# Spacing of the deferred scale-and-transpose steps between the mixing half and the work that follows it

A Trainium2 kernel in Tile, reviewed for correctness before it was run.

## The reference

~~~python
import math
import jax, jax.numpy as jnp
from jax import lax
import numpy as np
D_MODEL = 1024
BATCH = 1
SEQ = 2048
DEPTH = 1
HG_HEADS = 4
HG_KDIM = 128
HG_VDIM = 128
HG_WIDTH = HG_HEADS * HG_KDIM
CHUNK = 32
LRU_WIDTH = 512
LRU_BLOCKS = 8
LRU_BLOCK_DIM = LRU_WIDTH // LRU_BLOCKS
CONV_WIDTH = 4
LRU_C = 8.0
D_MIX = HG_WIDTH + LRU_WIDTH
D_IN = 4 * HG_WIDTH + 2 * LRU_WIDTH
D_FF = -(-8 * D_MODEL // (3 * 256)) * 256
EPS = 1e-6
kernel_name = 'hybrid_hgrn2_rglru_parallel_heads'
def rms_norm(x, w):
    xf = x.astype(jnp.float32)
    y = xf * lax.rsqrt(jnp.mean(xf * xf, axis=-1, keepdims=True) + EPS)
    return (y * w.astype(jnp.float32)).astype(x.dtype)
def hgrn2_mix(q, f_logit, i, g, lb, norm_w):
    B, S, _ = q.shape
    out_dtype = q.dtype
    qf = jax.nn.silu(q.astype(jnp.float32))
    f = lb + (1.0 - lb) * jax.nn.sigmoid(f_logit.astype(jnp.float32))
    log_f = jnp.log(f)
    k = 1.0 - f
    v = i.astype(jnp.float32)
    n_chunks = S // CHUNK
    def to_chunks(t, d):
        return t.reshape(B, n_chunks, CHUNK, HG_HEADS, d).transpose(1, 0, 3, 2, 4)
    qc, kc, gc, vc = to_chunks(qf, HG_KDIM), to_chunks(k, HG_KDIM), to_chunks(log_f, HG_KDIM), to_chunks(v, HG_VDIM)
    causal = jnp.tril(jnp.ones((CHUNK, CHUNK), dtype=bool))
    def step(state, xs):
        q_, k_, lg, v_ = xs
        b = jnp.cumsum(lg, axis=-2)
        b_last = b[..., -1:, :]
        q_dec = q_ * jnp.exp(b)
        k_dec = k_ * jnp.exp(-b)
        scores = jnp.where(causal, jnp.einsum('bhtk,bhsk->bhts', q_dec, k_dec), 0.0)
        o = jnp.einsum('bhts,bhsv->bhtv', scores, v_) + jnp.einsum('bhtk,bhkv->bhtv', q_dec, state)
        k_state = k_ * jnp.exp(b_last - b)
        new_state = jnp.exp(b_last)[..., 0, :, None] * state + jnp.einsum('bhsk,bhsv->bhkv', k_state, v_)
        return new_state, o
    state0 = jnp.zeros((B, HG_HEADS, HG_KDIM, HG_VDIM), jnp.float32)
    _, o = lax.scan(step, state0, (qc, kc, gc, vc))
    o = o.transpose(1, 0, 3, 2, 4).reshape(B, S, HG_HEADS, HG_VDIM)
    o = o * lax.rsqrt(jnp.mean(o * o, axis=-1, keepdims=True) + EPS) * norm_w.astype(jnp.float32)
    o = o * jax.nn.silu(g.astype(jnp.float32).reshape(B, S, HG_HEADS, HG_VDIM))
    return o.reshape(B, S, HG_WIDTH).astype(out_dtype)
def rglru_mix(xb, gate_b, conv_w, conv_b, wa, ba, wx, bx, a_param):
    B, S, W = xb.shape
    out_dtype = xb.dtype
    x_pad = jnp.pad(xb, ((0, 0), (CONV_WIDTH - 1, 0), (0, 0)))
    xc = conv_b + sum(x_pad[:, tap:tap + S] * conv_w[tap] for tap in range(CONV_WIDTH))
    xc = xc.astype(jnp.float32)
    xblk = xc.reshape(B, S, LRU_BLOCKS, LRU_BLOCK_DIM)
    r = jax.nn.sigmoid(jnp.einsum('bsnd,nde->bsne', xblk, wa.astype(jnp.float32)).reshape(B, S, W) + ba)
    ig = jax.nn.sigmoid(jnp.einsum('bsnd,nde->bsne', xblk, wx.astype(jnp.float32)).reshape(B, S, W) + bx)
    log_a = -LRU_C * r * jax.nn.softplus(-a_param.astype(jnp.float32))
    a = jnp.exp(log_a)
    b_in = jnp.sqrt(-jnp.expm1(2.0 * log_a)) * (ig * xc)
    def combine(lhs, rhs):
        a1, b1 = lhs
        a2, b2 = rhs
        return a1 * a2, a2 * b1 + b2
    _, h = lax.associative_scan(combine, (a, b_in), axis=1)
    y = h * jax.nn.gelu(gate_b.astype(jnp.float32), approximate=True)
    return y.astype(out_dtype)
def setup_inputs(seed: int = 0) -> dict:
    key = jax.random.key(seed)
    ks = jax.random.split(key, 20)
    f32 = jnp.float32
    nrm = lambda k, shape, scale: (jax.random.normal(k, shape, f32) * scale)
    s_lru = jax.random.uniform(ks[12], (DEPTH, LRU_WIDTH), f32, 0.9, 0.999) ** (1.0 / LRU_C)
    return {
        'x': nrm(ks[0], (BATCH, SEQ, D_MODEL), 1.0),
        'mix_norm_w': 1.0 + nrm(ks[1], (DEPTH, D_MODEL), 0.02),
        'w_in': nrm(ks[2], (DEPTH, D_MODEL, D_IN), D_MODEL ** -0.5),
        'hg_lb': nrm(ks[3], (DEPTH + 1, HG_WIDTH), 0.5),
        'hg_norm_w': 1.0 + nrm(ks[4], (DEPTH, HG_VDIM), 0.02),
        'conv_w': nrm(ks[5], (DEPTH, CONV_WIDTH, LRU_WIDTH), CONV_WIDTH ** -0.5),
        'conv_b': nrm(ks[6], (DEPTH, LRU_WIDTH), 0.02),
        'lru_wa': nrm(ks[7], (DEPTH, LRU_BLOCKS, LRU_BLOCK_DIM, LRU_BLOCK_DIM), LRU_BLOCK_DIM ** -0.5),
        'lru_ba': nrm(ks[8], (DEPTH, LRU_WIDTH), 0.02),
        'lru_wx': nrm(ks[9], (DEPTH, LRU_BLOCKS, LRU_BLOCK_DIM, LRU_BLOCK_DIM), LRU_BLOCK_DIM ** -0.5),
        'lru_bx': nrm(ks[10], (DEPTH, LRU_WIDTH), 0.02),
        'lru_a': jnp.log(s_lru) - jnp.log1p(-s_lru),
        'w_out': nrm(ks[11], (DEPTH, D_MIX, D_MODEL), D_MIX ** -0.5),
        'ffn_norm_w': 1.0 + nrm(ks[13], (DEPTH, D_MODEL), 0.02),
        'w_gate_up': nrm(ks[14], (DEPTH, D_MODEL, 2 * D_FF), D_MODEL ** -0.5),
        'w_down': nrm(ks[15], (DEPTH, D_FF, D_MODEL), D_FF ** -0.5),
        'final_norm_w': 1.0 + nrm(ks[16], (D_MODEL,), 0.02),
    }
def reference(x, mix_norm_w, w_in, hg_lb, hg_norm_w, conv_w, conv_b, lru_wa, lru_ba,
              lru_wx, lru_bx, lru_a, w_out, ffn_norm_w, w_gate_up, w_down, final_norm_w):
    lb_all = jnp.cumsum(jax.nn.softmax(hg_lb.astype(jnp.float32), axis=0), axis=0)
    h = x
    for l in range(DEPTH):
        xn = rms_norm(h, mix_norm_w[l])
        proj = jnp.einsum('bsd,de->bse', xn, w_in[l])
        q, f_logit, i_v, g, lru_x, lru_gate = jnp.split(
            proj, [HG_WIDTH, 2 * HG_WIDTH, 3 * HG_WIDTH, 4 * HG_WIDTH, 4 * HG_WIDTH + LRU_WIDTH], axis=-1)
        o_hg = hgrn2_mix(q, f_logit, i_v, g, lb_all[l], hg_norm_w[l])
        o_lru = rglru_mix(lru_x, lru_gate, conv_w[l], conv_b[l], lru_wa[l], lru_ba[l],
                          lru_wx[l], lru_bx[l], lru_a[l])
        mixed = jnp.concatenate([o_hg, o_lru], axis=-1)
        h = h + jnp.einsum('bse,ed->bsd', mixed, w_out[l])
        hn = rms_norm(h, ffn_norm_w[l])
        gate, up = jnp.split(jnp.einsum('bsd,df->bsf', hn, w_gate_up[l]), 2, axis=-1)
        h = h + jnp.einsum('bsf,fd->bsd', jax.nn.silu(gate) * up, w_down[l])
    return rms_norm(h, final_norm_w)
_drawn_inputs = setup_inputs
def setup_inputs(seed=0):
    import zlib
    import numpy as np
    out = dict(_drawn_inputs(seed))
    spreads = {}
    factors = {'mix_norm_w': 3.557,
     'hg_norm_w': 6.789,
     'lru_ba': 29.469,
     'lru_bx': 26.912,
     'ffn_norm_w': 11.897,
     'final_norm_w': 8.159,
     'conv_b': 3.298}
    for name, (base, spread) in spreads.items():
        noise = np.random.default_rng([zlib.crc32(name.encode()), seed]).standard_normal(out[name].shape)
        drawn = base * np.exp(spread * noise) if base else spread * noise
        out[name] = __import__('jax').numpy.asarray(drawn.astype(out[name].dtype))
    for name, factor in factors.items():
        out[name] = (out[name] * factor).astype(out[name].dtype)
    return out
~~~

## The kernel before

This version passed the check below.

Parts that the change does not touch are left out, as marked.

~~~python
from contextlib import ExitStack
import concourse.bass as bass
import concourse.tile as tile
from concourse import mybir
from concourse._compat import with_exitstack
from concourse.masks import make_identity
F32 = mybir.dt.float32
F32R = mybir.dt.float32r
AF = mybir.ActivationFunctionType
ALU = mybir.AluOpType
P = 128
SEQ = 2048
D = 1024
KT = D // P
HEADS = 4
NU = 4
DFF = 2816
NF = DFF // P
EPS = 1e-6
T = 1024
CW = 512
NC = T // CW
TPC = CW // P
NTT = T // P
SUB = 32
NPAIR = NF // 2
C_LB0, C_LB1, C_CONVW, C_CONVB, C_BA, C_BX, C_A, C_NW, C_HN = 0, 4, 8, 24, 28, 32, 36, 40, 48
N_COLS = 49
@with_exitstack
def hybrid_layer(ctx: ExitStack, tc: tile.TileContext, x, x_t, norm_w, cols, w_in, gate_w, w_out, w_gu, w_down, out):
    nc = tc.nc
    const = ctx.enter_context(tc.tile_pool(name="const", bufs=1))
    sb = ctx.enter_context(tc.tile_pool(name="sb", bufs=1))
    small = ctx.enter_context(tc.tile_pool(name="small", bufs=2))
    psp = ctx.enter_context(tc.tile_pool(name="ps", bufs=4, space=bass.MemoryType.PSUM))
    dram = ctx.enter_context(tc.tile_pool(name="dram", bufs=1, space=bass.MemoryType.DRAM))
    def f(t):
        return t.bitcast(F32)
    def page(nm, dt=F32):
        return sb.tile([P, CW], dt, tag="pg", name=nm, bufs=16)
    def xin(nm):
        return sb.tile([P, CW], F32, tag="xin", name=nm, bufs=4)
    def block(nm, dt=F32R):
        return sb.tile([P, 4, CW], dt, tag="bt", name=nm, bufs=14)
    def wslot(nm, shape=(P, D)):
        return sb.tile(list(shape), F32R, tag="w", name=nm, bufs=9)
    def rawt(nm, shape=(P, D)):
        return sb.tile(list(shape), F32, tag="raw", name=nm, bufs=3)
    def late(nm):
        return sb.tile([P, CW], F32, tag="late", name=nm, bufs=5)
    def bank(nm):
        return psp.tile([P, CW], F32, tag="mm", name=nm)
    def aux(nm):
        return psp.tile([P, CW], F32, tag="aux", name=nm)
    ident = const.tile([P, P], F32, name="ident")
    make_identity(nc, ident)
    mask = const.tile([P, CW], mybir.dt.bfloat16, name="mask")
    nc.gpsimd.memset(mask, 1.0)
    nc.gpsimd.memset(mask.rearrange("p (n s) -> p n s", s=SUB)[:, :, 0:1], 0.0)
    keep = const.tile([P, SUB], mybir.dt.uint8, name="keep")
    tri = sb.tile([P, CW], F32, tag="pg", name="tri", bufs=16)
# ... lines 62 to 68 left out
    for i in range(2):
        s = const.tile([P, TPC, P], F32, name=f"sct{i}")
        nc.gpsimd.memset(s, 0.0)
        sc_t.append(s)
    carry = const.tile([P, 2, HEADS, P], F32, name="carry")
    nc.gpsimd.memset(carry[:, 0], 0.0)
    hist = const.tile([P, NU, 3], F32, name="hist")
    nc.gpsimd.memset(hist, 0.0)
    hst = const.tile([P, NU], F32, name="hst")
    nc.gpsimd.memset(hst, 0.0)
    v = nc.vector
    ones = const.tile([P, 1], F32, name="ones")
    nc.gpsimd.memset(ones, 1.0)
    tinies = const.tile([P, 17, 4], F32, name="tinies")
# ... lines 83 to 88 left out
    par = const.tile([P, N_COLS], F32, name="par")
    def parameters():
# ... lines 91 to 107 left out
        v.tensor_scalar(out=omlb, in0=lb, scalar1=-1.0, scalar2=1.0, op0=ALU.mult, op1=ALU.add)
        v.tensor_scalar(out=nomlb, in0=omlb, scalar1=-1.0, scalar2=None, op0=ALU.mult)
        za = par[:, C_A : C_A + 4]
        zabs, ze, zs, zs2, zp, zr, msp, nmsp = (tiny() for _ in range(8))
        v.tensor_scalar(out=zr, in0=za, scalar1=-1.0, scalar2=None, op0=ALU.mult)
        v.tensor_tensor(out=zabs, in0=za, in1=zr, op=ALU.max)
        nc.scalar.activation(out=ze, in_=zabs, func=AF.Exp, scale=-1.0)
        v.tensor_scalar(out=zr, in0=ze, scalar1=2.0, scalar2=None, op0=ALU.add)
        v.reciprocal(out=zr, in_=zr)
        v.tensor_tensor(out=zs, in0=ze, in1=zr, op=ALU.mult)
        v.tensor_tensor(out=zs2, in0=zs, in1=zs, op=ALU.mult)
        v.tensor_scalar(out=zp, in0=zs2, scalar1=1.0 / 15.0, scalar2=None, op0=ALU.mult)
        for c in (13.0, 11.0, 9.0, 7.0, 5.0, 3.0):
            v.scalar_tensor_tensor(out=zp, in0=zp, scalar=1.0 / c, in1=zs2, op0=ALU.add, op1=ALU.mult)
        v.scalar_tensor_tensor(out=zp, in0=zp, scalar=1.0, in1=zs, op0=ALU.add, op1=ALU.mult)
        v.tensor_scalar(out=zr, in0=za, scalar1=-1.0, scalar2=0.0, op0=ALU.mult, op1=ALU.max)
        v.scalar_tensor_tensor(out=zr, in0=zp, scalar=2.0, in1=zr, op0=ALU.mult, op1=ALU.add)
        v.tensor_scalar(out=msp, in0=zr, scalar1=8.0, scalar2=None, op0=ALU.mult)
        v.tensor_scalar(out=nmsp, in0=zr, scalar1=-8.0, scalar2=None, op0=ALU.mult)
        return lb, omlb, nomlb, msp, nmsp, gwh, gwl
    class Stream:
# ... lines 129 to 162 left out
    def rstd_of(parts, nm):
        ss = small.tile([P, 4], F32, tag="ss", name="ss_" + nm, bufs=6)
# ... lines 165 to 170 left out
        return rs
    def split(dst, src, scale=None):
        if scale is None:
            nc.scalar.copy(out=dst[0], in_=src)
            v.tensor_tensor(out=dst[1], in0=src, in1=f(dst[0]), op=ALU.subtract)
# ... lines 176 to 182 left out
    def transposed(tt, n, src, nm):
# ... lines 184 to 186 left out
        return ps.rearrange("p (k t) -> p k t", t=P)
    def transpose_in(dst, tt, n, src, nm, scale=None):
        split([dst[s][n][:, :, tt * P : (tt + 1) * P] for s in range(2)], transposed(tt, n, src, nm), scale)
    def feat_mm(w, xt, nm):
# ... lines 191 to 210 left out
    def hg_pre(h, psq, psf, nm):
# ... lines 212 to 234 left out
        eB = small.tile([P, TPC, 4], F32, tag="eB", name="eB" + nm)
        v.tensor_copy(out=eB, in_=eb.rearrange("p (n j s) -> p n j s", j=4, s=SUB)[:, :, :, SUB - 1])
        G = small.tile([P, TPC, 4], F32, tag="G", name="G" + nm)
# ... lines 238 to 244 left out
        QI, W = page("QI" + nm), page("W" + nm)
        qv, ev, nv, iv, wv = q5(sq), q5(eb), q5(nx), q5(QI), q5(W)
        X, Y, A, B = 0, 1, 0, 1
# ... lines 248 to 267 left out
    def hg_mid(h, c, st, vt, nm):
# ... lines 269 to 297 left out
        S = late("S" + nm)
# ... lines 299 to 304 left out
    def hg_post(h, st, vt, nm):
# ... lines 306 to 312 left out
        ss = small.tile([P, TPC], F32, tag="oss", name="oss" + nm)
        jk = late("ojk" + nm)
        for n in range(TPC):
            ns = slice(n * P, (n + 1) * P)
            nc.scalar.activation(out=jk[:, ns], in_=po[:, ns], func=AF.Square, scale=float(P) ** -0.5, accum_out=ss[:, n : n + 1])
        v.tensor_scalar(out=ss, in0=ss, scalar1=EPS, scalar2=None, op0=ALU.add)
        nc.gpsimd.tensor_tensor(out=ss, in0=ss, in1=mhalf, op=ALU.pow)
        v.tensor_tensor(
            out=vt[:, :, hs], in0=po.rearrange("p (n e) -> p n e", e=P), in1=ss.unsqueeze(2).broadcast_to([P, TPC, P]), op=ALU.mult
        )
    def lru_pre(u, psx, psg, nm):
        xp = sb.tile([P, CW + 4], F32, tag="pg", name="xp" + nm, bufs=16)
# ... lines 325 to 384 left out
    def norm_steps(half, c):
        o = half * T + c * CW
        box = {}
        def stat(tt):
# ... lines 389 to 393 left out
            ts = slice(tt * P, (tt + 1) * P)
            nc.gpsimd.tensor_scalar(out=dg[:, ts], in0=ident, scalar1=rs, scalar2=None, op0=ALU.mult)
            nc.tensor.matmul(pbc[:, ts], lhsT=ones.broadcast_to([P, P]), rhs=dg[:, ts], start=True, stop=True)
        def apply(k):
# ... lines 398 to 404 left out
            split([part(box["xn"], s, k) for s in range(2)], p)
        return box, [lambda tt=tt: stat(tt) for tt in range(TPC)], [lambda k=k: apply(k) for k in range(KT)]
    def tt_(out, a, b, op, e=None):
        (e or v).tensor_tensor(out=out, in0=a, in1=b, op=op)
    LET = dict(p1="a", p2="b", p3="c", p4="d", p5="e", p6="f", p7="g")
    ADD, SUB_, MUL = ALU.add, ALU.subtract, ALU.mult
    def acts(src, nm, direct):
# ... lines 412 to 455 left out
        def rest(i):
            name = ("p3", "p4")[i]
            ops[name] = [block(f"act_{LET[name]}{s}_{nm}") for s in range(2)]
            for k in range(4):
                put(name, k, held[k][i])
        steps = [lambda: load(0)]
        for k in range(4):
            steps.append(lambda k=k: (one(k), load(k + 1) if k < 3 else None))
            steps.append(lambda k=k: two(k))
        if direct:
            return ops, steps, []
        return ops, [[lambda k=k: early(k) for k in range(4)], steps], [lambda: rest(0), lambda: rest(1)]
    ORDER = ("p1", "p5", "p6", "p7", "p2", "p3", "p4")
    class Sums:
        def __init__(self, src, nm):
            self.src, self.nm, self.op, self.raw, self.done = src, nm, {}, [None, None], set()
        def load(self, i):
            r = rawt(f"raw{i}_{self.nm}", (P, 2, CW))
            nc.sync.dma_start(out=r, in_=self.src[:, :, i * CW : (i + 1) * CW].rearrange("u p k -> p u k"))
            self.raw[i] = r
        def make(self, i):
            (a11, a21), (a12, a22) = ([r[:, u, :] for u in range(2)] if r is not None else (None, None) for r in self.raw)
            nm, name = self.nm, ORDER[i]
            if name == "p1":
# ... lines 480 to 519 left out
    def ffn_up(half, bops, between=()):
        between = list(between)
        q0 = half * 2 * NPAIR
        for q in range(q0, q0 + 2 * NPAIR):
# ... lines 524 to 530 left out
            for i, name in enumerate(ORDER):
# ... lines 532 to 568 left out
                else:
# ... lines 570 to 573 left out
                    else:
                        tt_(u2, u2, sg21, MUL)
                        store(half, j, a11, u2, a21, a22)
                if nxt is not None and not end:
                    nxt.make(i)
                    nxt.done.add(i)
                if between:
                    between.pop(0)()
                if nn is not None and i in (0, 4) and quads[q + 2][0] == half:
                    nn.load(i // 4)
            made.pop(q)
# ... lines 585 to 648 left out
    DORDER = ("p1", "p2", "p6", "p5", "p3", "p7", "p4")
    class Group:
        def __init__(self, half, j0, n):
            self.half, self.j0, self.n, self.nm = half, j0, n, f"{half}_{j0}"
            self.a, self.w, self.b, self.raws, self.t2 = {}, {}, None, {}, None
        def load(self):
            wv = w_down[2 * self.j0 : 2 * (self.j0 + self.n)].rearrange("(g u) p (n w) -> u n p g w", u=2, n=2)
# ... lines 656 to 670 left out
        def make(self, i, part):
# ... lines 672 to 685 left out
            if part == 1:
                d, x, y = {
                    "p1": (b[0, 0], b[0, 1], b[0, 0]),
                    "p6": (b[0, 1], b[1, 1], b[0, 1]),
                    "p5": (b[1, 0], b[1, 0], self.t2),
                }.get(name, (None, None, None))
                if d is not None:
                    tt_(d[:, 0:n, :], x[:, 0:n, :], y[:, 0:n, :], SUB_)
    def down_quads(half, groups, hp, last):
        groups = [Group(half, j0, n) for j0, n in groups]
        seq = [(g, i) for g in groups for i in range(7)]
        def fetch(s):
            if s < len(seq):
                seq[s][0].fetch(seq[s][1])
        def make(s, part):
            if s < len(seq):
                seq[s][0].make(seq[s][1], part)
        u2 = {}
        groups[0].load()
        fetch(0)
        for q in range(4):
            make(0, q)
        fetch(1)
        for s, (gr, i) in enumerate(seq):
            name, nm = DORDER[i], gr.nm
            end = gr is groups[-1]
            if name in ("p1", "p5"):
                ma = [bank(f"pda{name[1]}_{tt}_{nm}") for tt in range(TPC)]
            elif name in ("p6", "p7"):
                mb = [aux(f"pdb{name[1]}_{tt}_{nm}") for tt in range(TPC)]
            ps_ = mb if name in ("p6", "p7", "p4") else ma
            a, w = gr.a.pop(name), gr.w.pop(name)
            first = name in ("p1", "p6", "p5", "p7")
            for tt in range(TPC):
                tsl = slice(tt * P, (tt + 1) * P)
                ps = ps_[tt]
                for q in range(gr.n):
                    ahi, alo = (a[q // 2][z][:, q % 2, tsl] for z in range(2))
                    whi, wlo = (w[z][:, q, :] for z in range(2))
                    for n, (x, y) in enumerate(((ahi, whi), (ahi, wlo), (alo, whi))):
                        nc.tensor.matmul(
                            ps, lhsT=x, rhs=y, start=first and q + n == 0, stop=q == gr.n - 1 and n == 2, skip_group_check=not first
                        )
                h00, h01 = hp[tt]
                h10, h11 = hp[TPC + tt]
                if name == "p1":
                    if tt not in u2:
                        u2[tt] = xin(f"u2_{tt}_{nm}")
                        nc.scalar.copy(out=u2[tt], in_=ps)
                    else:
                        tt_(u2[tt], u2[tt], ps, ADD)
                elif name == "p2":
                    tt_(h00, h00, ps, ADD)
                elif name == "p6":
                    tt_(u2[tt], u2[tt], ps, ADD)
                    if end:
                        for p in (h01, h10, h11):
                            tt_(p, p, u2[tt], ADD)
                elif name == "p5":
                    tt_(h11, h11, ps, ADD)
                elif name == "p3":
                    tt_(h01, h01, ps, ADD)
                    if end and last:
                        finish(half, tt, hp[tt])
                elif name == "p7":
                    tt_(h11, h11, ps, ADD)
                else:
                    tt_(h10, h10, ps, ADD)
                    if end and last:
                        finish(half, TPC + tt, hp[TPC + tt])
                make(s + 1, tt)
                if tt == 1:
                    fetch(s + 2)
            if name == "p5" and not end:
                groups[groups.index(gr) + 1].load()
    h_d = [[[dram.tile([P, CW], F32, name=f"h{i}_{g}_{n}") for n in range(2)] for g in range(NTT)] for i in range(2)]
    hn_d = [[dram.tile([4, P, T], F32, name=f"hn{i}_{n}") for n in range(2)] for i in range(2)]
    PLAIN = [(0, j) for j in range(8, NPAIR)]
    a_d = {0: {2 * j + u: [dram.tile([P, CW], F32, name=f"a{2 * j + u}_{c}") for c in range(2)] for _, j in PLAIN for u in range(2)}}
    ao_d = [{name: dram.tile([NPAIR, P, CW], F32, name=f"ao{i}_{name}") for name in ORDER} for i in range(2)]
    bops = {}
    for half in range(2):
        t0 = half * T
        if half == 0:
            xt = [norm_first()]
            ws.ahead(4)
            nb, stats, applies = norm_steps(0, 1)
            for f_ in stats:
                f_()
            later = []
            lb, omlb, nomlb, msp, nmsp, gwh, gwl = parameters()
        for c in range(NC):
            if c == 1 and half == 0:
                for f_ in applies:
                    f_()
                xt.append(nb["xn"])
            xn = xt[c]
            if c == 0:
                wv = ws.take(4)
                vts = []
            vt = block(f"v{half}_{c}", F32)
            vts.append(vt)
            for tt in range(TPC):
                ps = tok_mm(wv, xn, tt, f"pv{half}_{c}_{tt}")
                nc.scalar.copy(out=vt[:, tt, :], in_=ps)
                if later:
                    later.pop(0)()
        ys = [block(f"y{half}_{c}", F32) for c in range(NC)]
        pend = []
        def run_pending():
            for p in pend:
                p.pop(0)()
            pend[:] = [p for p in pend if p]
        for s in range(8):
            i = s // 2
            ws.ahead(2)
            wa, wb = ws.take(2)
            ws.ahead(2)
            for c in range(NC):
                nm = f"{half}_{s}_{c}"
                pa = feat_mm(wa, xt[c], "pa" + nm)
                run_pending()
                pb = feat_mm(wb, xt[c], "pb" + nm)
                if s % 2 == 0:
                    st = hg_pre(i, pa, pb, nm)
                    nxt = [
                        lambda i=i, st=st, c=c, nm=nm: hg_mid(i, c, st, vts[c], nm),
                        lambda i=i, st=st, c=c, nm=nm: hg_post(i, st, vts[c], nm),
                    ]
                else:
                    r = lru_pre(i, pa, pb, nm)
                    nxt = [lambda i=i, r=r, c=c, nm=nm: lru_post(i, *r, ys[c], nm)]
                pend.append(nxt)
        wg = ws.take(4)
        mixes = []
        for c in range(NC):
            for tt in range(TPC):
                ps = tok_mm(wg, xt[c], tt, f"pg{half}_{c}_{tt}")
                run_pending()
                sg = page(f"sg{half}_{c}_{tt}")
                nc.scalar.activation(out=sg, in_=ps, func=AF.Silu)
                v.tensor_tensor(out=vts[c][:, tt, :], in0=vts[c][:, tt, :], in1=sg, op=ALU.mult)
            mx = act_tile(f"mx{half}_{c}")
            for tt in range(TPC):
                transpose_in(mx, tt, 0, vts[c][:, tt, :], f"o{half}_{c}_{tt}", par[:, C_HN : C_HN + 1])
            for u in range(NU):
                split([part(mx, s, 4 + u) for s in range(2)], ys[c][:, u, :])
            mixes.append(mx)
        wffn = wvec(1, f"wffn{half}")
        if half == 0:
            boxes, steps = [], [[], []]
            for c in range(NC):
                nb, stats, applies = norm_steps(1, c)
                boxes.append(nb)
                steps[c] = stats + applies
        else:
            bops[0], steps, last = acts(hn_d[0], "0", False)
        hp = {}
        def scale_h(half, g, wffn, hp):
            rs = rstd_of(hp[g], f"hs{half}_{g}")
            for n in range(2):
                p = hp[g][n]
                v.scalar_tensor_tensor(out=p, in0=p, scalar=rs, in1=wffn[:, n * CW : (n + 1) * CW], op0=MUL, op1=MUL)
        def turn_h(half, g, hp):
            nm = f"hs{half}_{g}"
            for n in range(2):
                pt = transposed(g, n, hp[g][n], nm)
                q = late(f"ht{nm}_{n}")
                nc.scalar.copy(out=q.rearrange("p (k t) -> p k t", t=P), in_=pt)
                nc.sync.dma_start(
                    out=hn_d[half][n][:, :, g * P : (g + 1) * P].rearrange("k p t -> p k t"), in_=q.rearrange("p (k t) -> p k t", t=P)
                )
        later, turns = [], []
        for c in range(NC):
            todo = len(steps[c])
            for n in range(2):
                wo = ws.take(4)
                for tt in range(TPC):
                    g = c * TPC + tt
                    nm = f"h{half}_{g}_{n}"
                    xr = xin("xr" + nm)
                    nc.sync.dma_start(out=xr, in_=x[t0 + g * P : t0 + (g + 1) * P, n * CW : (n + 1) * CW])
                    ps = tok_mm(wo, mixes[c], tt, "po" + nm)
                    hp.setdefault(g, [None, None])[n] = page(nm)
                    v.tensor_tensor(out=hp[g][n], in0=xr, in1=ps, op=ALU.add)
                    nc.sync.dma_start(out=h_d[half][g][n], in_=hp[g][n])
                    if n == 1:
                        later.append(lambda half=half, g=g, wffn=wffn, hp=hp: scale_h(half, g, wffn, hp))
                        turns.append(lambda half=half, g=g, hp=hp: turn_h(half, g, hp))
                    if (n, c) != (1, 1):
                        if len(turns) > 2 or (n == 0 and turns):
                            turns.pop(0)()
                        if later:
                            later.pop(0)()
                    i = n * TPC + tt + 1
                    while steps[c] and todo - len(steps[c]) < -(-todo * i // 8):
                        steps[c].pop(0)()
                    if half == 1 and c == 1 and n == 1 and tt == 0:
                        sums_start(0)
                        sums(0).make(0)
                        sums(0).done.add(0)
        later = [lambda a=later, b=turns, i=i: ([a.pop(0)()] if a else 0, b.pop(0)() if i > 1 and b else 0) for i in range(7)]
        if half == 0:
            xt = [b["xn"] for b in boxes]
        else:
            first = sums(0)
            for i in range(1, 7):
                if i in (3, 5):
                    last.pop(0)()
                first.make(i)
                first.done.add(i)
            sums(1).load(0)
            sums(1).load(1)
    for half in range(2):
        ffn_up(half, bops[half], later if half == 0 else ())
        hp = residual(half)
        if half == 0:
            down_quads(0, ((0, 4), (4, 4)), hp, False)
            bops[1], steps, last = acts(hn_d[1], "1", True)
            extra = steps + last
            for c in range(NC):
                down_plain(0, c, range(16, NF), hp, extra)
            fin.clear()
            q = 2 * NPAIR
            sums_start(q)
            for i in range(7):
                sums(q).make(i)
                sums(q).done.add(i)
            sums(q + 1).load(0)
            sums(q + 1).load(1)
        else:
            down_quads(1, ((0, 4), (4, 4), (8, 3)), hp, True)
_INS = ["x", "x_t", "norm_w", "cols", "w_in", "gate_w", "w_out", "w_gu", "w_down"]
def _layout(i):
    import numpy as np
    a = {k: np.asarray(t) for k, t in i.items()}
    W = 512
    def by_rows(w):
        n = w.shape[1] // W
        w = w.reshape(4, 2, P, n, W).transpose(3, 0, 2, 1, 4)
        return w.reshape(n * 4, P, D)
    def by_cols(w):
        n = w.shape[1] // P
        return w.reshape(KT, P, n, P).transpose(2, 1, 0, 3).reshape(n, P, D)
    w = a["w_in"][0]
    q, f_, v_, g_, lx, lg = (w[:, j * W : (j + 1) * W] for j in range(6))
    units = [by_rows(v_)]
    for j in range(4):
        s = slice(j * P, (j + 1) * P)
        units += [by_cols(t[:, s]) for t in (q, f_, lx, lg)]
    units.append(by_rows(g_))
    def col(t):
        return t.reshape(-1, 4, P).transpose(2, 0, 1).reshape(P, -1)
    cols = [col(t) for t in (a["hg_lb"], a["conv_w"][0], a["conv_b"], a["lru_ba"], a["lru_bx"], a["lru_a"])]
    cols = np.concatenate(cols + [a["mix_norm_w"][0].reshape(KT, P).T, a["hg_norm_w"][0][:, None]], axis=1)
    gate_w = np.zeros((P, 2, NU, P), np.float32)
    for m, t in enumerate((a["lru_wa"][0], a["lru_wx"][0])):
        for b in range(8):
            o = (b % 2) * 64
            gate_w[o : o + 64, m, b // 2, o : o + 64] = t[b]
    return {
        "x": a["x"][0],
        "x_t": a["x"][0].T,
        "norm_w": np.stack([a["mix_norm_w"][0], a["ffn_norm_w"][0], a["final_norm_w"]]),
        "cols": cols,
        "w_in": np.concatenate(units, axis=0),
        "gate_w": gate_w.reshape(P, D),
        "w_out": by_rows(a["w_out"][0]),
        "w_gu": by_cols(a["w_gate_up"][0]),
        "w_down": a["w_down"][0].reshape(NF, P, D),
    }
def kernel(**inputs):
    import numpy as np
    import concourse.bacc as bacc
    from concourse.bass_utils import run_bass_kernel_spmd
    laid = _layout(inputs)
    nc = bacc.Bacc("TRN2", target_bir_lowering=False, num_devices=1, dynamic_dma_scratch_size=1024)
    arrays, args = {}, []
    for name in _INS:
        t = np.ascontiguousarray(laid[name])
        arrays["in_" + name] = t
        args.append(nc.dram_tensor("in_" + name, t.shape, mybir.dt.from_np(t.dtype), kind="ExternalInput").ap())
    o = nc.dram_tensor("out_h", (SEQ, D), mybir.dt.float32, kind="ExternalOutput").ap()
    with tile.TileContext(nc, schedule_with_timeline_sim=True) as tc:
        hybrid_layer(tc, *args, o)
    r = run_bass_kernel_spmd(nc, [arrays], core_ids=[0])
    return r.results[0]["out_h"].reshape(1, SEQ, D)
~~~

## The change

After the out-projection of each half, four FFN-norm scalings and four transpose-and-store steps are left over, packed into seven callbacks. The change puts an empty callback before each of them, so that the consumer runs a real step only at every second pop. The extra DVE, PE and DMA work should then spread more evenly behind the following matmuls. The arithmetic and the buffers are unchanged.

~~~diff
--- before.py
+++ after.py
@@ -884,8 +884,9 @@
                         sums_start(0)
                         sums(0).make(0)
                         sums(0).done.add(0)
         later = [lambda a=later, b=turns, i=i: ([a.pop(0)()] if a else 0, b.pop(0)() if i > 1 and b else 0) for i in range(7)]
+        later = [f for a in later for f in (lambda: None, a)]
         if half == 0:
             xt = [b["xn"] for b in boxes]
         else:
             first = sums(0)
~~~

## The check

The check is the build for the chip, then a run in the instruction-level simulator with its race detector on. The run must end, and the outputs must be finite and agree with the reference within bounds. The ways it can end:

A. it passes
B. a data race: two accesses to the same memory (SBUF, PSUM or DRAM) that nothing orders, a PSUM bank conflict among them
C. a semaphore race: a wait that different increments can meet, or an increment or clear that is not ordered with a wait and can change what the wait sees
D. deadlock or hang: instructions wait on each other for ever, whether the build finds the cycle, the simulator stops, or the run times out
E. NaN or inf turns up in an output or on the way
F. wrong values: finite, but they differ from the reference by more than the check allows
G. a read of memory that was never written or still holds another tile's data, or an access out of bounds
H. the build refuses the kernel: no space, an operand or instruction that the hardware rules do not allow, or a check of the builder such as low-precision accumulation
I. the chip stops the program with an error

## The review, before the run

**What is in the list.** In the out-projection loop, `later` and `turns` receive g=0..3 at c=0, n=1 and g=4..7 at c=1, n=1. The guard `if (n, c) != (1, 1)` stops pops in the last block. Groups 0..3 are fully scaled and turned by c=1, n=0, tt=1.

What remains is scale_h(4..7) and turn_h(4..7). The seven callbacks run them as follows:
- i0: scale 4
- i1: scale 5
- i2: scale 6, turn 4
- i3: scale 7, turn 5
- i4: turn 6
- i5: turn 7
- i6: nothing

After the change there are 14 entries: no-op, i0, no-op, i1, and so on up to i6.

**Consumer of half 1's list.** `ffn_up(half, bops[half], later if half == 0 else ())` pops once per product. That is 2*NPAIR quads times 7 products, or 154 pops, so all 14 entries run. turn 7 lands at entry 11, in the second quad. `hn_d[1]` is read by `acts(hn_d[1], "1", True)` only after `down_quads(0, ...)`, so every column is written first.

**Consumer of half 0's list.** This list is drained in half 1 by the v projection, with `if later: later.pop(0)()` inside `for c in range(NC)` and `for tt in range(TPC)`. With NC = 2 and TPC = 4 that gives exactly 8 pops.
- Before: 7 entries against 8 pops, so everything ran.
- After: 14 entries against 8 pops. The pops are no-op, i0, no-op, i1, no-op, i2, no-op, i3.

Six entries are left, and i4 and i5 among them hold turn_h(6) and turn_h(7). Nothing between the v loop and the out-projection pops `later`; `run_pending` works on `pend`. Then half 1 executes `later, turns = [], []`, and the remaining entries are discarded. This is the place that deserves the least trust.

**What is lost.** turn_h is the writer of `hn_d[half][n][:, :, g * P : (g + 1) * P]`. For half 0, columns 768..1023 of both `hn_d[0][0]` and `hn_d[0][1]` are never written. These are separately named DRAM tiles, and no other shown line fills them.

In half 1, `acts(hn_d[0], "0", False)` builds the FFN operand blocks from this tensor. Its loader body is elided, but the FFN of half 0 needs all 1024 tokens. Tile can order a read only after writes that were traced, and no write exists for those 256 columns.

The simulator holds NaN there. The loads read that NaN, and the block sums, hi/lo splits and matmuls of the FFN all depend on what is loaded. The seven-product scheme adds token blocks to one another, so tokens 256..511 are likely to be hit as well as 768..1023.

**Other suspicions.**
- Closures: `a=later` and `b=turns` bind the old lists before `later` is rebound. The comprehension's `f` and `a` are local to it, so the bitcast helper `f` is not replaced. Safe.
- `h_d`: each page is stored inside the out-projection loop, before scale_h, so the residual is complete. Safe.
- Scaling order: scale 4 to 7 all run in the 8 pops, and turns 4 and 5 follow their own scales. Safe.
- `pg` slots in half 1: `hp` holds 16 pages against `bufs=16`. Groups 4..7 now keep eight of them longer, into quad 1. The page use of `ffn_up` is partly elided, so a slot cycle found at build cannot be excluded. However, ready transposes may move ahead, and eight pages are already free.
- `late` and PSUM slots: turn_h takes the same tiles as before and only moves later. Each PSUM tile is evacuated by the copy right after it, and Tile orders it.
- Races and semaphores: no manual synchronisation is added. Tile orders the conflicting tile accesses that are traced here.
- Numerics: no arithmetic changes.

**How it shows.** The root is a read of never-written DRAM. Since such memory holds NaN, and a DMA copy of it is otherwise legal, the likely first report is a non-finite value in an intermediate or in the output. A report naming the unwritten read itself is the close alternative.

Chances: A 2%, B 1%, C 1%, D 8%, E 48%, F 4%, G 34%, H 1%, I 1%.

Forecast: E.

## The result

The version produced NaN or inf.

~~~text
NonfiniteError: hn0_0_132 has 32768 nan elements, 50%
~~~

## The repair

A later version passed the same check. Against the failing version:

~~~diff
--- before.py
+++ after.py
@@ -879,19 +879,19 @@
                             later.pop(0)()
                     i = n * TPC + tt + 1
                     while steps[c] and todo - len(steps[c]) < -(-todo * i // 8):
                         steps[c].pop(0)()
                     if half == 1 and c == 1 and n == 1 and tt == 0:
                         sums_start(0)
                         sums(0).make(0)
                         sums(0).done.add(0)
         later = [lambda a=later, b=turns, i=i: ([a.pop(0)()] if a else 0, b.pop(0)() if i > 1 and b else 0) for i in range(7)]
-        later = [f for a in later for f in (lambda: None, a)]
+        later = [f for a in later for f in ((lambda: None, a) if half else (a,))]
         if half == 0:
             xt = [b["xn"] for b in boxes]
         else:
             first = sums(0)
             for i in range(1, 7):
                 if i in (3, 5):
                     last.pop(0)()
                 first.make(i)
                 first.done.add(i)
~~~

## Why

The fault is the added line `later = [f for a in later for f in (lambda: None, a)]`. It doubles the callback list in both halves, but only one of the two consumers pops often enough to drain it.

**What the list holds.** The out-projection loop leaves `scale_h` and `turn_h` for groups 4 to 7, because `if (n, c) != (1, 1)` stops popping in the last block. Seven callbacks carry them:
- i0 and i1: scale 4 and scale 5
- i2: scale 6 and turn 4
- i3: scale 7 and turn 5
- i4: turn 6
- i5: turn 7
- i6: nothing

After the change there are 14 entries, alternating no-op and real.

**The consumer for half 0.** Half 0's list is drained in half 1 by `if later: later.pop(0)()` in the v projection. That statement runs NC * TPC = 2 * 4 = 8 times. Seven entries fitted. Of 14, the eight pops take four no-ops and i0 to i3. The out-projection of half 1 then executes `later, turns = [], []`, so i4 and i5 are dropped while the kernel is being traced. No instruction for turns 6 and 7 of half 0 is ever emitted.

**From there to the message.** `turn_h` stores into `hn_d[half][n][:, :, g * P : (g + 1) * P]`. Without g = 6 and g = 7, columns 768 to 1023 of `hn0_0` and `hn0_1` stay unwritten, and the simulator fills unwritten memory with NaN.

The message names `hn0_0`, and 32768 elements at 50% implies 65536 checked elements. The whole tile has 4 * 128 * 1024 = 524288, so the checked region is one eighth of it. One k-slice of 128 partitions by the 512 columns 512 to 1023 has that size. Its missing part is 128 * 256 = 32768, exactly half. Turns 4 and 5 wrote the other half. The count therefore fits two lost turns.

**The other consumer.** Half 1's list goes to `ffn_up(half, bops[half], later if half == 0 else ())`. It offers 2 * NPAIR * 7 = 22 * 7 = 154 pops, ample for 14 entries.

**The repair.** The only changed line is `later = [f for a in later for f in ((lambda: None, a) if half else (a,))]`. With `half` equal to 0 it leaves seven entries for eight pops, so turns 6 and 7 are traced again and the stores exist. With `half` equal to 1 it keeps the spacing. This cures the fault, since the missing writes return; it does not merely quiet the check. That the later version passed with half 1 still doubled shows the no-ops themselves did no harm in half 1, where the pops suffice. The rest of the repair is context and plays no part.

**Not settled.** The loader inside `acts` is left out, so the shape of the checked view is inferred from the counts. The meaning of the suffix `_132` is not shown. That `hn0_1` has the same gap follows from the loop over `n`, but the run stopped on `hn0_0`. How far the NaN would have spread through the seven-product scheme was not run.

## On a chip

Yes: the stores for tokens 768 to 1023 of half 0 are absent from the program, so on a chip the FFN would read whatever those DRAM bytes held, giving wrong results for at least those tokens, unless the bytes happened to hold the right values, and probably no error. The missing stores rest on the code; what unwritten DRAM holds on a chip, and so whether the result is finite, is shown by nothing here and was not run.

## The review in hindsight

The review was right in cause and letter. The deciding step was to treat the two consumers of `later` separately and count each: 154 pops for half 1's list, 8 for half 0's. Writing out the order "no-op, i0, no-op, i1, no-op, i2, no-op, i3" then showed which turns were lost, and `later, turns = [], []` showed that nothing picks them up later.

The review then turned lost callbacks into lost bytes: turns 6 and 7 give columns 768 to 1023 of both `hn_d[0]` tiles. The report of 32768 NaN elements at 50% of a 65536-element region fits that span.

Choosing E over G was the less certain step. It rested on unwritten memory being NaN and a DMA of it being otherwise legal, and the report was indeed a non-finite value in an intermediate. The remark that tokens 256 to 511 are likely to be hit as well remains untested, because the check stopped at `hn0_0`.

## What to carry to other kernels

When deferred work sits in a list that another loop drains with `if later: later.pop(0)()`, count entries against pops for every consumer of that list, because such a drain leaves surplus work behind without any complaint. Look for the line that rebinds the list and ask what is still in it at that moment. Padding with no-ops drops real work where pops are scarce: here 14 entries fitted 154 pops but not 8. Where pops are plentiful, check as well that each delayed store is still traced before the read that needs it and that the tiles held longer still fit their slots. Dependency tracking cannot help, since a store that was never traced gives a read nothing to wait for.
